# A change to a kernel

A Trainium2 kernel in Tile. Each change is traced through the code before it is run; then its result is given, and at the end why.

## The inputs

From the reference program:

~~~python
D_MODEL = 1024
BATCH = 1
SEQ = 256
DEPTH = 1
GLA_HEADS = 4
GLA_DK = 128
GLA_DV = 128
GLA_RANK = 16
GLA_TAU = 16.0
GLA_CHUNK = 16
DIL_PATTERNS = ((128, 1), (512, 4), (2048, 16))
DIL_GROUPS = 3
DIL_HEADS = 4
DIL_DH = 128
DIL_BLOCK = 128
N_GROUPS = 4
EXPERTS_PER_GROUP = 8
N_EXPERTS = N_GROUPS * EXPERTS_PER_GROUP
TOP_K = 2
D_EXPERT = 512
MOE_BLOCK = 128
EPS = 1e-6
GLA_QK_W = GLA_HEADS * GLA_DK
GLA_V_W = GLA_HEADS * GLA_DV
DIL_W = DIL_HEADS * DIL_DH
SPLIT_SIZES = (GLA_QK_W, GLA_QK_W, GLA_V_W, GLA_V_W, GLA_RANK) + (DIL_W,) * (3 * DIL_GROUPS)
IN_COLS = sum(SPLIT_SIZES)
SPLIT_POINTS = tuple(int(v) for v in np.cumsum(SPLIT_SIZES)[:-1])
ALIBI_SLOPES = tuple(2.0 ** (-8.0 * (i + 1) / (DIL_GROUPS * DIL_HEADS)) for i in range(DIL_GROUPS * DIL_HEADS))
DEPTH_2 = 2
N_MEM = 256
NORM_EPS = 1e-6
A_HEAD_DIM = 64
A_WIDTH = D_MODEL // 2
A_HEADS = A_WIDTH // A_HEAD_DIM
A_DECAY_LORA = 64
A_ICLR_LORA = 64
A_GATE_LORA = 128
A_GN_EPS = 64e-5
X_HEADS = 4
def setup_inputs(seed=0):
    out = dict(first_inputs(seed))
    for name, value in second_inputs(seed + 1).items():
        if name != "x":
            out[name + "_2"] = value
    return out
def setup_inputs(seed=0):
    import zlib
    import numpy as np
    out = dict(_drawn_inputs(seed))
    spreads = {}
    factors = {'dil_q_norm_g': 7.616,
     'dil_k_norm_g': 8.0,
     'b_branch_gate': 8.0,
     'b_router_group': 8.0,
     'b_router_expert': 2.797,
     'mem_norm_w_2': 8.0,
     'final_norm_w_2': 8.308,
     'norm_cross_w_2': 8.0,
     'rwkv_w2_2': 7.256,
     'rwkv_k_k_2': 3.857,
     'rwkv_k_a_2': 2.73,
     'rwkv_ln_w_2': 7.967,
     'rwkv_ln_b_2': 7.074,
     'ret_ln_w_2': 7.362,
     'diff_lq1_2': 8.0,
     'diff_lk1_2': 4.355,
     'diff_lq2_2': 64.0,
     'diff_lk2_2': 7.924,
     'diff_ln_w_2': 6.826,
     'norm_mlp_w_2': 3.11}
    for name, (base, spread) in spreads.items():
        noise = np.random.default_rng([zlib.crc32(name.encode()), seed]).standard_normal(out[name].shape)
        drawn = base * np.exp(spread * noise) if base else spread * noise
        out[name] = jnp.asarray(drawn.astype(out[name].dtype))
    for name, factor in factors.items():
        out[name] = (out[name] * factor).astype(out[name].dtype)
    return out
~~~

## The kernel

This version passes the check below. Parts that the changes do not touch are left out, as marked.

~~~python
import math
from contextlib import ExitStack, contextmanager
import numpy as np
import concourse.bass as bass
import concourse.tile as tile
from concourse import mybir
import concourse._compat as _compat
def _warn_once_fixed(msg, *args, **kwargs):
    kwargs.pop("level", None)
_compat.warn_once_per_call_stack = _warn_once_fixed
_compat.log.warn_once_per_call_stack = _warn_once_fixed
try:
# ... lines 13 to 20 left out
OP = mybir.AluOpType
AX = mybir.AxisListType
PSUM = bass.MemoryType.PSUM
EPS = 1e-6
# ... lines 25 to 37 left out
        same = s // blk == q // blk
# ... lines 39 to 92 left out
class K:
    def __init__(s, nc, tc, I, ctx, ring=3):
        s.nc, s.tc, s.I = nc, tc, I
# ... lines 96 to 98 left out
        s.cst = ctx.enter_context(tc.tile_pool(name="cst", bufs=1))
        s.ringp = ctx.enter_context(tc.tile_pool(name="ring", bufs=ring))
        s.cvp = ctx.enter_context(tc.tile_pool(name="cv", bufs=4))
        s.smp = ctx.enter_context(tc.tile_pool(name="sm", bufs=2))
        s.mmp = ctx.enter_context(tc.tile_pool(name="mm", bufs=4, space=PSUM))
        s.psp = ctx.enter_context(tc.tile_pool(name="ps", bufs=4, space=PSUM))
    @contextmanager
    def phase(s, name, t4):
        with s.tc.tile_pool(name=name, bufs=1, reuse_waits="tile") as s.ph:
# ... lines 108 to 110 left out
            with s.tc.tile_pool(name=name + "t", bufs=t4, reuse_waits="tile") as s.t4p:
                yield
    def t4(s, shape, dt=F32, name="t4"):
        return s.t4p.tile([128] + list(shape), dt, name=name, tag="t4", padded_shape=None)
    def small(s, n, name="sml", dt=F32, p=128, bufs=None):
        return s.smp.tile([p, n], dt, name=name, tag="s_" + name, bufs=bufs)
    def one(s, n, name, dt=F32):
        return s.ph.tile([128, n], dt, name=name, tag="o_" + name)
    def mm(s, shape, name="mm"):
        return s.mmp.tile([128] + list(shape), F32, name=name, tag="mm")
    def ps(s, shape, name="ps"):
        return s.psp.tile([128] + list(shape), F32, name=name, tag="ps")
# ... lines 123 to 127 left out
    def pieces(s, w, cols=None):
        kc = w.shape[1]
        lo, hi = cols or (0, w.shape[2])
        c = min(hi - lo, 512)
        step = 512 // c
        return [(k0, min(step, kc - k0), n0, c) for k0 in range(0, kc, step) for n0 in range(lo, hi, c)]
    def split_piece(s, w, k0, nk, n0, c):
        hi = s.cvp.tile([128, nk, c], F32R, name="whi", tag="whi")
        lo = s.cvp.tile([128, nk, c], F32R, name="wlo", tag="wlo")
# ... lines 137 to 148 left out
    def split(s, src, name, scale=1.0):
        hi = s.t4(list(src.shape[1:]), F32R, name + "h")
        lo = s.t4(list(src.shape[1:]), F32R, name + "l")
        s.nc.scalar.mul(hi, src, scale)
        if scale == 1.0:
            s.nc.vector.tensor_sub(lo, src, hi.bitcast(F32))
        else:
            s.nc.vector.scalar_tensor_tensor(lo.rearrange("p a b -> p (a b)"), src.rearrange("p a b -> p (a b)"), scale,
                                             hi.bitcast(F32).rearrange("p a b -> p (a b)"),
                                             op0=OP.mult, op1=OP.subtract)
        return hi, lo
# ... lines 160 to 164 left out
    def tok_steps(s, aT, w, out, ks=None, start=True, stop=True):
        kc = w.shape[1]
        ks = range(kc) if ks is None else ks
        for k0, nk, _, hi, lo in s.split_chunks(w, ks=ks):
            for m in range(2):
                for k in range(k0, k0 + nk):
                    xh, xl = aT[k]
                    ms = slice(m * 128, m * 128 + 128)
# ... lines 173 to 177 left out
        for k0, nk, _, hi, lo in s.split_chunks(w):
# ... lines 179 to 220 left out
    def rsqrt(s, ss, n, div, eps=EPS):
        v = s.small(n, "rv", bufs=4)
        s.nc.vector.tensor_scalar(v, ss, 1.0 / div, eps, op0=OP.mult, op1=OP.add)
        r = s.small(n, "rs", bufs=4)
        s.nc.gpsimd.tensor_tensor(r, v, s.mhalf[:, :n], op=OP.pow)
        return r
    def stat(s):
        return s.small(4, "ss")
    def square(s, ss, x, half):
        nc = s.nc
        hs = slice(half * 512, half * 512 + 512)
# ... lines 232 to 243 left out
    def feat_half(s, x, h, gcol, name, tiles=None):
        nc = s.nc
        hi, lo = tiles or [s.cst.tile([128, 4, 256], F32R, name=f"{name}{a}", tag=f"aT{h}{a}") for a in "hl"]
        for kk in range(0, 4, 2):
            p = s.ps([2, 256], "tp")
# ... lines 249 to 261 left out
    def norm_T(s, x, gcol, name):
        rs = s.norm_scale(x)
# ... lines 264 to 286 left out
    def scaled(s, p, n, row, scale=None):
# ... lines 288 to 300 left out
        s.ident, s.par, s.par2 = pk[:, 0:128], pk[:, 128:128 + NP1], pk[:, 128 + NP1:]
# ... lines 302 to 323 left out
    def gla(s, aT, win):
# ... lines 325 to 371 left out
        for m in range(2):
            p6[m] = s.ps([4, 128], "p6")
            for h in range(4):
                hs = slice(h * 128, h * 128 + 128)
# ... lines 376 to 378 left out
            for h in range(4):
                hs = slice(h * 128, h * 128 + 128)
# ... lines 381 to 416 left out
        on = s.t4([2, 4, 128], name="on")
        for m in range(2):
            p = s.mm([4, 128], "po")
            for h in range(4):
                hs = slice(h * 128, h * 128 + 128)
# ... lines 422 to 427 left out
            p = s.ps([2, 256], "tp")
# ... lines 429 to 433 left out
        hi, lo = s.split(oT, "goT")
        return [(hi[:, h], lo[:, h]) for h in range(4)]
    def head_scale(s, out, p, nh):
# ... lines 437 to 441 left out
        nc.vector.tensor_reduce(sq, j, axis=AX.X, op=OP.add)
        rs = s.rsqrt(sq, nh, e)
# ... lines 444 to 451 left out
            t = s.ps([2, 256], "tp")
# ... lines 453 to 469 left out
    def dilated(s, aT, win, before_softmax):
# ... lines 471 to 507 left out
        nc.vector.tensor_reduce(mx, mxg, axis=AX.X, op=OP.max, negate=True)
# ... lines 509 to 522 left out
        for h in range(4):
            po = s.mm([256], "dpo")
            hs = slice(h * 128, h * 128 + 128)
            for g in range(3):
# ... lines 527 to 534 left out
                nc.tensor.matmul(po[:, 128:], vs[g][:, 1, hs], pT[:, 2], start=False, stop=(g == 2),
                                 skip_group_check=True)
# ... lines 537 to 539 left out
    def part1(s, x, nx):
        nc = s.nc
        I = s.I
# ... lines 543 to 551 left out
        for half in range(2):
# ... lines 553 to 557 left out
            pg = s.proj_feat(gT, wg)
# ... lines 559 to 567 left out
            hi, lo = s.split(gates[0], "mg", 0.5)
# ... lines 569 to 577 left out
        s.before = s.moec[:, 32:160]
# ... lines 579 to 583 left out
        nc.vector.tensor_reduce(mx, v, axis=AX.X, op=OP.max)
# ... lines 585 to 589 left out
        nc.vector.tensor_reduce(ix, c, axis=AX.X, op=OP.min)
# ... lines 591 to 594 left out
    def route(s, x, nx):
# ... lines 596 to 601 left out
        rs, xT = nx["rs"], nx["aT"]
# ... lines 603 to 627 left out
        nc.vector.tensor_reduce(gs, ge, axis=AX.X, op=OP.add)
# ... lines 629 to 667 left out
    def at(s, i, shape, dt=F32, name="at"):
# ... lines 669 to 689 left out
    def expert(s, xe, gu, wd):
        nc = s.nc
        pg = s.ps([2, 128], "pgu")
# ... lines 693 to 704 left out
        py = s.ps([256], "py")
# ... lines 706 to 725 left out
        I = s.I
# ... lines 727 to 744 left out
    def moe(s, x, routed, tab, nx):
# ... lines 746 to 774 left out
        for r in range(4):
            rs = slice(256 * r, 256 * r + 256)
# ... lines 777 to 788 left out
        nc.vector.tensor_reduce(nov, cmp, axis=AX.X, op=OP.add)
# ... lines 790 to 813 left out
    def overflow(s, x, xh, xl, gw, pos, tab):
        nc = s.nc
        I = s.I
        dt, di = tab
        n = nc.values_load(di[0:1, 1:2], min_val=0, max_val=16)
        with s.tc.For_i(0, n, 1) as b:
# ... lines 820 to 848 left out
            for r in range(4):
# ... lines 850 to 853 left out
                rs = slice(256 * r, 256 * r + 256)
                nc.vector.tensor_add(x[:, :, rs], x[:, :, rs], po)
    def load_p2_consts(s):
# ... lines 857 to 865 left out
        s.rwc = b[:, 0:962]
        s.spare = b[:, 1024:2048]
        s.omm = b[:, 962:976]
        nc.vector.tensor_scalar(s.omm, s.par2[:, 56:70], -1.0, 1.0, op0=OP.mult, op1=OP.add)
    def shifted(s, z, f0, dst, nf, Mt):
        nc = s.nc
        nc.vector.memset(Mt[:, :, 0:1], 0.0)
        for f in range(nf):
            c = f0 + f
            nc.scalar.activation(Mt[:, f, 1:257], z[:, f], AF.Copy, scale=s.par2[:, 56 + c:57 + c])
            nc.vector.scalar_tensor_tensor(dst[:, f], z[:, f], s.omm[:, c:c + 1], Mt[:, f, 0:256],
                                           op0=OP.mult, op1=OP.add)
    def rwkv(s, aT, row, win, more):
        nc = s.nc
        par = s.par2
        kt = lambda i, shape, name: s.keep.tile([128] + shape, F32, name=name, tag="mT" + ("0h", "0l", "1h", "1l")[i])
        big = lambda name: s.t4([4, 256], name=name)
        fm = lambda t: t.rearrange("p f t -> p (f t)")
# ... lines 884 to 890 left out
        s.cum64 = s.ph.tile([128, 3, 128], F32R, name="cum64")
        nc.scalar.copy(s.cum64, s.cumf.rearrange("p (a b) -> p a b", a=3))
# ... lines 893 to 910 left out
        for m in range(2):
# ... lines 912 to 915 left out
            nc.scalar.copy(sh[:, m], d)
# ... lines 917 to 919 left out
        for b in range(2):
            p = s.ps([2, 256], "pa")
            for q in range(2):
# ... lines 923 to 925 left out
                nc.scalar.activation(aG[:, f], p[:, q], AF.Sigmoid, bias=par[:, 70 + f:71 + f])
        nc.scalar.activation(sgd, low[:, 1], AF.Sigmoid)
        g = kt(0, [4, 256], "gG")
        for b in range(2):
            p = s.ps([2, 256], "pg")
# ... lines 931 to 933 left out
            nc.scalar.copy(g[:, 2 * b:2 * b + 2], p)
        cdec = -math.exp(-0.5)
        E = [kt(1, [4, 256], "E0")] + [big(f"E{i}") for i in range(1, 4)]
        for m in range(2):
            ms = slice(m * 128, m * 128 + 128)
            for f in range(4):
                fs = slice(f * 128, f * 128 + 128)
# ... lines 941 to 943 left out
                for i in range(3):
                    nc.scalar.activation(E[i][:, f, ms], p[:, i], AF.Exp, scale=cdec)
                nc.scalar.activation(E[3][:, f, ms], p[:, 0], AF.Exp, scale=-cdec)
                if f % 2:
                    s.pump()
        pl = s.ph.tile([128, 4, 4], F32, name="plast")
        nc.vector.tensor_copy(pl, E[0][:, :, 63:256:64])
        s.finish()
        km = big("km")
        for f in range(4):
            nc.vector.tensor_scalar(km[:, f], aG[:, f], 1.0, par[:, 78 + f:79 + f], op0=OP.subtract, op1=OP.mult)
        nc.vector.scalar_tensor_tensor(fm(km), fm(km), 1.0, fm(k), op0=OP.add, op1=OP.mult)
        r = big("rr")
        def put_r():
            for f in range(4):
                nc.vector.tensor_mul(AR[f // 2][:, f % 2, :, 1], r[:, f].rearrange("p (m t) -> p m t", m=2),
                                     E[0][:, f].rearrange("p (m t) -> p m t", m=2))
            for f in range(4):
                nc.vector.scalar_tensor_tensor(r[:, f], r[:, f], par[:, 82 + f:83 + f], km[:, f],
                                               op0=OP.mult, op1=OP.mult)
        AR = [kt(2 + i, [2, 2, 2, 128], "AR") for i in range(2)]
        mixed(0, 0, r, put_r)
        ksq = s.t4([4, 256], name="ksq")
        for f in range(4):
            nc.scalar.activation(ksq[:, f], k[:, f], AF.Square, scale=par[:, 74 + f:75 + f])
        s.pump(2)
        pss = s.ps([2, 8], "pss")
        hi2 = s.rwc[:, 960:962]
# ... lines 972 to 975 left out
        kss = s.small(16, "kss")
        nc.vector.tensor_scalar(kss, pss.rearrange("p m h -> p (m h)"), 1e-24, None, op0=OP.max)
        krs = s.small(16, "krs")
# ... lines 979 to 981 left out
        for m in range(2):
            nc.tensor.transpose(prt[:8, m * 128:m * 128 + 128], krs[:, 8 * m:8 * m + 8], s.ident)
        krT = s.ph.tile([8, 256], F32, name="krT")
# ... lines 985 to 987 left out
        for b in range(2):
# ... lines 989 to 992 left out
            for q in range(2):
                f = 2 * b + q
                nc.vector.scalar_tensor_tensor(kn[:, f], k[:, f], par[:, 74 + f:75 + f], p[:, q],
                                               op0=OP.mult, op1=OP.mult)
        for b in range(2):
            bs = slice(2 * b, 2 * b + 2)
            for q in range(2):
                f = 2 * b + q
                nc.vector.scalar_tensor_tensor(AR[b][:, q, :, 0], E[1][:, f].rearrange("p (m t) -> p m t", m=2), -1.0,
                                               kn[:, f].rearrange("p (m t) -> p m t", m=2), op0=OP.mult, op1=OP.mult)
        nc.vector.tensor_mul(fm(kn), fm(kn), fm(aG))
        Bt = big("Bt")
        nc.vector.tensor_mul(fm(Bt), fm(kn), fm(E[3]))
        Bh = big("Bh")
        nc.gpsimd.tensor_mul(fm(Bh), fm(kn), fm(E[2]))
        s.pump()
        TT = [s.t4([8, 128], name="TT") for _ in range(2)]
        for b in range(2):
            for h in range(2):
                hp = slice(64 * h, 64 * h + 64)
                p = s.ps([2, 2, 128], "ptt")
                for q in range(2):
                    for m in range(2):
                        nc.tensor.matmul(p[:, q, m], Bt[hp, 2 * b + q, m * 128:m * 128 + 128], AR[b][hp, q, m, 0],
                                         start=True, stop=True)
                for q in range(2):
                    u = 4 * q + 2 * h
                    nc.vector.tensor_mul(TT[b][:, u:u + 2], p[:, q],
                                         s.rwc[:, 0:128][:, None, :].to_broadcast([128, 2, 128]))
# ... lines 1022 to 1024 left out
        Kt = big("Kt")
        nc.vector.tensor_mul(fm(Kt), fm(km), fm(E[3]))
        Kh = big("Kh")
        nc.gpsimd.tensor_mul(fm(Kh), fm(km), fm(E[2]))
# ... lines 1029 to 1031 left out
        tok = {}
        def token_major(name, src):
            t = tok[name] = s.t4([2, 512], name="tk" + name)
            for m in range(2):
                p = s.ps([512], "ptk")
                for f in range(4):
                    nc.tensor.transpose(p[:, f * 128:f * 128 + 128], src[:, f, m * 128:m * 128 + 128], s.ident)
                nc.scalar.copy(t[:, m], p)
        s.pump(3)
        token_major("B", Bh)
        token_major("K", Kh)
        inv = s.spare.rearrange("p (a c t) -> p a c t", a=4, c=16)
        TB, XB, pr = inv[:, 0], inv[:, 1:3], inv[:, 3]
# ... lines 1045 to 1048 left out
        for j in range(15):
            col = XB[:, 0, 0:j + 1, j:j + 1].to_broadcast([128, j + 1, 15 - j])
            tb = TB[:, j:j + 1, j + 1:].to_broadcast([128, j + 1, 15 - j])
            rest = XB[:, 0, 0:j + 1, j + 1:]
            nc.gpsimd.tensor_mul(pr[:, 0:j + 1, j + 1:], col, tb)
            nc.gpsimd.tensor_add(rest, rest, pr[:, 0:j + 1, j + 1:])
# ... lines 1055 to 1064 left out
        m16, m32 = s.rwc[:, 512:640], s.rwc[:, 640:768]
        for q in range(2):
            for lev in range(2):
                mk = (m16, m32)[lev][:, None, :].to_broadcast([128, 4, 128])
# ... lines 1069 to 1073 left out
                    z = s.t4([4, 128], name="xz")
                    nc.vector.tensor_mul(z, p, mk)
                    pt = s.ps([4, 128], "pxt")
                    for u in us:
                        nc.tensor.matmul(pt[:, u - u0], z[:, u - u0], XX[0][q][:, u], start=True, stop=True)
                    if lev == 0:
                        px = s.ps([4, 128], "px")
                        for u in us:
                            nc.tensor.matmul(px[:, u - u0], XX[0][q][:, u], z[:, u - u0], start=True, stop=True)
                        nc.vector.tensor_add(XX[1][q][:, u0:u0 + 4], XX[1][q][:, u0:u0 + 4], px)
                    nc.vector.tensor_add(XX[0][q][:, u0:u0 + 4], XX[0][q][:, u0:u0 + 4], pt)
                    s.pump(2)
        s.finish()
        token_major("V", v)
        for b in range(2):
            p = s.ps([2, 256], "pbo")
            nc.tensor.matmul(p, s.rwc[:, 768:896], r[:, 2 * b:2 * b + 2], start=True, stop=True)
            nc.vector.tensor_mul(v[:, 2 * b:2 * b + 2], v[:, 2 * b:2 * b + 2], p)
# ... lines 1092 to 1217 stand in the diff
        for m in range(2):
            nc.vector.tensor_scalar(rope[:, m], s.rope[:, m], rs[:, m:m + 1], None, op0=OP.mult)
        R = {}
        def put_rotated(name, scale):
            def put(p):
                o = s.t4([2, 8, 2, 32], name="ro")
                t = s.t4([2, 8, 2, 32], name="rt")
                for m in range(2):
                    x = p[m].rearrange("p (h a k) -> p h a k", h=8, a=2)
                    cos = rope[:, m, 0:1].to_broadcast([128, 8, 32])
                    sin = rope[:, m, 1:2].to_broadcast([128, 8, 32])
                    nc.vector.tensor_mul(o[:, m, :, 0], x[:, :, 0], cos)
                    nc.vector.tensor_mul(o[:, m, :, 1], x[:, :, 0], sin)
                    nc.vector.tensor_mul(t[:, m, :, 0], x[:, :, 1], sin)
                    nc.vector.tensor_mul(t[:, m, :, 1], x[:, :, 1], cos)
                    nc.vector.tensor_sub(o[:, m, :, 0], o[:, m, :, 0], t[:, m, :, 0])
                    nc.vector.tensor_add(o[:, m, :, 1], o[:, m, :, 1], t[:, m, :, 1])
                out = R[name] = s.t4([4, 256], name="retqk")
                for b in range(2):
                    pt = s.ps([2, 256], "tp")
                    for q in range(2):
                        f = 2 * b + q
                        for m in range(2):
                            nc.tensor.transpose(pt[:, q, m * 128:m * 128 + 128],
                                                o[:, m].rearrange("p h a k -> p (h a k)")[:, f * 128:f * 128 + 128],
                                                s.ident)
                    nc.scalar.mul(out[:, 2 * b:2 * b + 2], pt, scale)
            return put
        def put_v(p):
            v = R["v"] = s.t4([2, 512], name="retv")
            for m in range(2):
                nc.scalar.activation(v[:, m], p[m], AF.Copy, scale=rs[:, m:m + 1])
        def put_g(p):
            sg = R["g"] = s.scaled(p, 4, row)
# ... lines 1252 to 1256 left out
        return R
    def retention(s, R):
        nc = s.nc
        q, k, v, sg = R["q"], R["k"], R["v"], R["g"]
        dmat = [s.t4([4, 256], name="dmat") for _ in range(2)]
        for b in range(2):
            nc.gpsimd.dma_start(dmat[b], s.I["dmat"][:, b * 1024:b * 1024 + 1024].rearrange("p (h i) -> p h i", h=4))
        po = [s.mm([8, 64], "rpo") for _ in range(2)]
        for h in range(8):
            hp = slice(64 * (h % 2), 64 * (h % 2) + 64)
            f = h // 2
            p = s.mm([384], "prs")
            nc.tensor.matmul(p[:, 0:256], k[hp, f, 0:128], q[hp, f], start=True, stop=True)
            nc.tensor.matmul(p[:, 256:384], k[hp, f, 128:256], q[hp, f, 128:256], start=True, stop=True)
            sc = s.cvp.tile([128, 384], F32, name="rsc", tag=("whi", "wlo")[h % 2])
            nc.vector.tensor_mul(sc[:, 0:256], p[:, 0:256], dmat[h // 4][:, h % 4])
            nc.vector.tensor_mul(sc[:, 256:384], p[:, 256:384], dmat[h // 4][:, h % 4, 0:128])
            hs = slice(h * 64, h * 64 + 64)
            nc.tensor.matmul(po[0][:, h], sc[:, 0:128], v[:, 0, hs], start=True, stop=True, skip_group_check=True)
            nc.tensor.matmul(po[1][:, h], sc[:, 128:256], v[:, 0, hs], start=True, stop=False, skip_group_check=True)
            nc.tensor.matmul(po[1][:, h], sc[:, 256:384], v[:, 1, hs], start=False, stop=True, skip_group_check=True)
        on = s.t4([2, 8, 64], name="ron")
        for m in range(2):
            s.head_scale(on[:, m], po[m], 8)
        oT = s.t4([4, 256], name="roT")
        for b in range(2):
            p = s.mm([2, 256], "tp")
            for q in range(2):
                f = 2 * b + q
                for m in range(2):
                    nc.tensor.transpose(p[:, q, m * 128:m * 128 + 128],
                                        on[:, m].rearrange("p h v -> p (h v)")[:, f * 128:f * 128 + 128], s.ident)
            for q in range(2):
                f = 2 * b + q
                nc.vector.scalar_tensor_tensor(oT[:, f], p[:, q], s.par2[:, 94 + f:95 + f], sg[:, f],
                                               op0=OP.mult, op1=OP.mult)
        hi, lo = s.split(oT, "roT")
        return [(hi[:, f], lo[:, f]) for f in range(4)]
    def add_proj(s, x, aT, w, nx, early=()):
        late = [k for k in range(8) if k not in early]
        ws, po = [], []
        for half in range(2):
            ws.append(s.load(w[:, half * 512:half * 512 + 512]))
            po.append([s.mm([512], "pt") for _ in range(2)])
            if early:
                for _ in s.tok_steps(aT, ws[half], po[half], early, True, False):
                    pass
            else:
                s.add_half(x, aT, ws[half], po[half], late, nx, half, early)
        if early:
            yield
            for half in range(2):
                s.add_half(x, aT, ws[half], po[half], late, nx, half, early)
    def add_half(s, x, aT, w, po, ks, nx, half, early):
        hs = slice(half * 512, half * 512 + 512)
        for _ in s.tok_steps(aT, w, po, ks, not early, True):
            pass
        for m in range(2):
            s.nc.vector.tensor_add(x[:, m, hs], x[:, m, hs], po[m])
        s.ready(nx, x, half)
    def hybrid(s, x, cur, nx):
        win = s.I["hyb_w_in_2"][0]
        aT, rs = cur["aT"], cur["rs"]
# ... lines 1320 to 1331 stand in the diff
        xm = [s.t4([1024], name="mem") for _ in range(2)]
        ss = s.small(2, "mss")
        for m in range(2):
            nc.scalar.dma_start(xm[m], s.I["mem_2"][0, m * 128:m * 128 + 128])
            j = s.t4([1024], name="junk")
            nc.scalar.activation(j, xm[m], AF.Square, accum_out=ss[:, m:m + 1])
        rs = s.rsqrt(ss, 2, 1024)
        for m in range(2):
            nc.vector.tensor_scalar(xm[m], xm[m], rs[:, m:m + 1], None, op0=OP.mult)
        s.mT = []
        for h in range(2):
            tiles = [s.keep.tile([128, 4, 256], F32R, name=f"mT{h}{a}") for a in "hl"]
            s.mT += s.feat_half(xm, h, s.par2[:, 0:8], "mem", tiles)
    def mem_kv(s, l, i, w):
        nc = s.nc
        d = s.tc.dram_tile([128] + ([4, 256] if i < 2 else [2, 512]), F32, name="spill")
        s.kv[l].append(d)
        for b in range(2):
            p = s.ps([2, 256], "pkv")
            done = s.pre.pop(id(w), (None, []))[1]
            for j, pc in enumerate(s.pieces(w, (256 * b, 256 * b + 256))):
                k0, nk, _, hi, lo = done[j] if j < len(done) else s.split_piece(w, *pc)
                for k in range(k0, k0 + nk):
                    xh, xl = s.mT[k]
                    for f in range(2):
                        fs = slice(f * 128, f * 128 + 128)
                        if i < 2:
                            s.mm3(p[:, f], hi[:, k - k0, fs], lo[:, k - k0, fs], xh, xl, k == 0 and f == 0, k == 7)
                        else:
                            s.mm3(p[:, f], xh[:, fs], xl[:, fs], hi[:, k - k0], lo[:, k - k0],
                                  k == 0 and f == 0, k == 7)
                yield
            t = s.keep.tile([128, 2, 256], F32, name="mkv", tag="mkv")
            nc.scalar.copy(t, p)
            nc.gpsimd.dma_start(d[:, 2 * b:2 * b + 2] if i < 2 else d[:, :, 256 * b:256 * b + 256], t)
    def unspill(s, ds):
        out = []
        for i, d in enumerate(ds):
            t = s.ph.tile([128] + list(d.shape[1:]), F32, name="kv", tag=f"kv{i}")
            s.nc.sync.dma_start(t, d)
            out.append(t)
        return out
    def xattn(s, x, l, kT, v, cur, nx):
        nc = s.nc
        aT, rs = cur["aT"], cur["rs"]
        q = [s.t4([4, 256], name="xq") for _ in range(2)]
        P = [s.t4([4, 256], name="xP") for _ in range(2)]
        mx = s.small(8, "xmx")
        den = s.small(8, "xden")
        rd = s.small(8, "xrd")
        oh = [s.t4([4, 256], F32R, name="xoh") for _ in range(2)]
        ol = [s.t4([4, 256], F32R, name="xol") for _ in range(2)]
        for half in range(2):
# ... lines 1385 to 1387 left out
            for h in (2 * half, 2 * half + 1):
                for m in range(2):
# ... lines 1390 to 1394 left out
                    nc.vector.tensor_reduce(mx[:, i:i + 1], ps, axis=AX.X, op=OP.max, negate=True)
                    nc.vector.tensor_mul(mx[:, i:i + 1], mx[:, i:i + 1], rs[:, m:m + 1])
                    nc.scalar.activation(P[m][:, h], ps, AF.Exp, bias=mx[:, i:i + 1], scale=rs[:, m:m + 1],
# ... lines 1398 to 1400 left out
        for h in range(4):
            pt = s.ps([2, 256], "tp")
            for c in range(2):
                for m in range(2):
                    nc.tensor.transpose(pt[:, c, m * 128:m * 128 + 128], P[m][:, h, c * 128:c * 128 + 128], s.ident)
            pT = s.t4([2, 256], name="xpT")
            nc.scalar.copy(pT, pt)
            po = s.ps([2, 256], "pxo")
            for d in range(2):
                ds = slice((h % 2) * 256 + d * 128, (h % 2) * 256 + d * 128 + 128)
                for c in range(2):
                    nc.tensor.matmul(po[:, d], v[h // 2][:, c, ds], pT[:, c], start=(c == 0), stop=(c == 1))
            hs = slice(2 * (h % 2), 2 * (h % 2) + 2)
            o1, o2 = oh[h // 2][:, hs], ol[h // 2][:, hs]
            nc.scalar.copy(o1, po)
            nc.vector.tensor_sub(o2, po, o1.bitcast(F32))
        list(s.add_proj(x, [(oh[c // 4][:, c % 4], ol[c // 4][:, c % 4]) for c in range(8)], s.I["xattn_w_o_2"][l], nx))
    def mlp(s, x, l, cur, nx):
        nc = s.nc
        aT = cur["aT"]
        rs2 = s.small(2, "rs2")
        nc.vector.tensor_mul(rs2, cur["rs"], cur["rs"])
        acc = [[s.mm([512], "macc") for _ in range(2)] for _ in range(2)]
        def first(j):
            p = s.proj_feat(aT, s.load(s.I["mlp_w1_2"][l][:, j * 512:j * 512 + 512]), pool="ps")
            r = s.t4([4, 256], name="mr")
            for b in range(2):
                bs = slice(2 * b, 2 * b + 2)
                nc.scalar.activation(r[:, bs], p[b], AF.Relu)
                nc.vector.scalar_tensor_tensor(r[:, bs], p[b], 0.0, r[:, bs], op0=OP.max, op1=OP.mult)
            return s.split(r, "ma")
        def second(j, hi, lo):
            w = s.load(s.I["mlp_w2_2"][l][j * 512:j * 512 + 512])
            for k0, nk, n0, wh, wl in s.split_chunks(w, j == 7):
                for m in range(2):
                    ms = slice(m * 128, m * 128 + 128)
                    for k in range(k0, k0 + nk):
                        s.mm3(acc[m][n0 // 512], hi[:, k, ms], lo[:, k, ms], wh[:, k - k0], wl[:, k - k0],
# ... lines 1439 to 1444 left out
        for half in range(2):
            hs = slice(half * 512, half * 512 + 512)
            for m in range(2):
                nc.vector.scalar_tensor_tensor(x[:, m, hs], acc[m][half], rs2[:, m:m + 1], x[:, m, hs],
                                               op0=OP.mult, op1=OP.add)
            s.ready(nx, x, half)
    def diff_bias(s):
        nc = s.nc
        rb = s.ph.tile([32, 8], F32, name="rb")
        nc.gpsimd.dma_start(rb, s.I["rel_bias_2"])
        bk = s.ph.tile([32, 256], F32, name="bk")
        nc.gpsimd.dma_start(bk, s.I["bucket"])
        fl = s.ph.tile([128, 128], F32, name="fl")
# ... lines 1458 to 1460 left out
        E = s.ph.tile([8, 384], F32, name="bE")
# ... lines 1462 to 1465 left out
        D = s.ph.tile([128, 8, 256], F32, name="bD")
        for blk in range(2):
            src = bass.AP(tensor=d.tensor, offset=d.offset + 129 - 128 * blk, ap=[[1, 128], [384, 8], [1, 128]])
            H = s.t4([8, 128], name="bH")
            nc.gpsimd.dma_start(H, src)
            for h0 in range(0, 8, 4):
                p = s.ps([4, 128], "pbH")
                for h in range(4):
                    nc.tensor.matmul(p[:, h], H[:, h0 + h], fl, start=True, stop=True)
                nc.scalar.copy(D[:, h0:h0 + 4, blk * 128:blk * 128 + 128], p)
        return D
    def diff(s, x, D, cur, nx):
        nc = s.nc
        I = s.I
        lam_init = 0.8 - 0.6 * math.exp(-0.3)
        win = I["diff_w_in_2"][0]
        lv = s.ph.tile([128, 4, 64], F32, name="lv")
        for i, n in enumerate(("diff_lq1_2", "diff_lk1_2", "diff_lq2_2", "diff_lk2_2")):
            nc.gpsimd.dma_start(lv[:, i], I[n].to_broadcast([128, 64]))
        ls = s.small(2, "ls")
        lj = s.ph.tile([128, 64], F32, name="lj")
        for i in range(2):
            nc.vector.tensor_mul(lj, lv[:, 2 * i], lv[:, 2 * i + 1])
            nc.vector.tensor_reduce(ls[:, i:i + 1], lj, axis=AX.X, op=OP.add)
        nc.scalar.activation(ls, ls, AF.Exp)
        nlam = s.ph.tile([128, 1], F32, name="nlam")
        nc.vector.tensor_sub(nlam, ls[:, 1:2], ls[:, 0:1])
        nc.vector.tensor_scalar(nlam, nlam, lam_init, None, op0=OP.subtract)
        aT, rs = cur["aT"], cur["rs"]
        row = s.tokens_row(rs)
        qk = []
        for i in range(2):
            t = []
            for half in range(2):
                c = i * 1024 + half * 512
                t.append(s.scaled(s.proj_feat(aT, s.load(win[:, c:c + 512])), 4, row, 0.125 if i == 0 else None))
            qk.append(t)
        q, k = qk
        v = [s.t4([1024], name="dfv") for _ in range(2)]
        for half in range(2):
            p = s.proj_tok(aT, s.load(win[:, 2048 + half * 512:2560 + half * 512]))
            for m in range(2):
                nc.scalar.activation(v[m][:, half * 512:half * 512 + 512], p[m], AF.Copy, scale=rs[:, m:m + 1])
        po = [[s.mm([4, 128], "dfo") for _ in range(2)] for _ in range(2)]
        for h in range(8):
            P = []
            mx = s.small(4, "fmx")
            den = s.small(4, "fden")
            for c in range(2):
                cp = slice(64 * c, 64 * c + 64)
                p = s.ps([384], "pds")
                qh, kh = q[h // 4][cp, h % 4], k[h // 4][cp, h % 4]
# ... lines 1518 to 1520 left out
                for m, (sl, bl) in enumerate(((slice(0, 128), slice(128, 256)), (slice(128, 384), slice(0, 256)))):
                    i = 2 * c + m
                    nc.vector.tensor_tensor_reduce(L[:, sl], D[:, h, bl], p[:, sl], op0=OP.add, op1=OP.max,
                                                   scale=1.0, scalar=-3e38, accum_out=mx[:, i:i + 1])
                P.append(L)
            nc.vector.tensor_scalar(mx, mx, -1.0, None, op0=OP.mult)
            for c in range(2):
                for m, sl in enumerate((slice(0, 128), slice(128, 384))):
                    i = 2 * c + m
                    nc.scalar.activation(P[c][:, sl], P[c][:, sl], AF.Exp, bias=mx[:, i:i + 1],
                                         accum_out=den[:, i:i + 1])
            rd = s.small(4, "frd")
            nc.vector.reciprocal(rd, den)
            nc.vector.tensor_scalar(rd[:, 2:4], rd[:, 2:4], nlam, None, op0=OP.mult)
            for m, sl in enumerate((slice(0, 128), slice(128, 384))):
                nc.vector.tensor_scalar(P[1][:, sl], P[1][:, sl], rd[:, 2 + m:3 + m], None, op0=OP.mult)
                nc.vector.scalar_tensor_tensor(P[0][:, sl], P[0][:, sl], rd[:, m:m + 1], P[1][:, sl],
                                               op0=OP.mult, op1=OP.add)
            pt = s.ps([3, 128], "tp")
            for i in range(3):
                nc.tensor.transpose(pt[:, i], P[0][:, i * 128:i * 128 + 128], s.ident)
            pT = s.t4([3, 128], name="dfT")
            nc.scalar.copy(pT, pt)
            hs = slice(h * 128, h * 128 + 128)
            o0, o1 = po[0][h // 4], po[1][h // 4]
            nc.tensor.matmul(o0[:, h % 4], pT[:, 0], v[0][:, hs], start=True, stop=True, skip_group_check=True)
            nc.tensor.matmul(o1[:, h % 4], pT[:, 1], v[0][:, hs], start=True, stop=False, skip_group_check=True)
            nc.tensor.matmul(o1[:, h % 4], pT[:, 2], v[1][:, hs], start=False, stop=True, skip_group_check=True)
        oT = []
        gl = s.small(1, "gl")
        nc.vector.tensor_scalar(gl, s.par2[:, 98:99], 1.0 - lam_init, None, op0=OP.mult)
        for hh in range(2):
            on = s.t4([2, 4, 128], name="don")
            for m in range(2):
                s.head_scale(on[:, m], po[m][hh], 4)
            hi = s.t4([4, 256], F32R, "dfh")
            lo = s.t4([4, 256], F32R, "dfl")
            for b in range(2):
                p = s.ps([2, 256], "tp")
# ... lines 1560 to 1576 left out
    def build(s, out):
        nc, tc, I = s.nc, s.tc, s.I
# ... lines 1579 to 1586 left out
        with tc.tile_pool(name="keep", bufs=1, reuse_waits="tile") as s.keep:
# ... lines 1588 to 1590 left out
            with tc.tile_pool(name="ringb", bufs=4, reuse_waits="tile") as s.ringb:
# ... lines 1592 to 1610 left out
def packed(i):
# ... lines 1612 to 1628 left out
    rwc = t.pop("rwc")
# ... lines 1630 to 1651 left out
    arrays, I = {}, {}
    for n, a in given.items():
        arrays[f"in_{n}_dram"] = a
        I[n] = nc.dram_tensor(f"in_{n}_dram", a.shape, mybir.dt.from_np(a.dtype), kind="ExternalInput").ap()
# ... lines 1656 to 1660 left out
~~~

## The check

Each version is built for the chip and then run in the instruction-level simulator with its race detector on. The run must end, and the outputs must be finite and agree with the reference within bounds. A version can fail by a data race, a semaphore race, a deadlock, NaN or inf, wrong values, a read of memory that it has not written, or a refusal by the build. The simulator fills memory that was never written with NaN and refuses most reads of bytes that still belong to an earlier tile. Tile gives a tile its slot at its first write; tiles of one tag take their slots in the order in which the code first writes them, while other ready work may be reordered; a deadlock over slots is found when the kernel is built. The race detector takes semaphore waits and drains, with what follows from them, as order. Queue order serves between TensorE's matmuls and transposes, except in the row-tile case below; on another engine it does not order a compute instruction's write after an earlier compute instruction's read, whatever the distance. It also counts as data races, when nothing orders them, two engines on one PSUM bank and 32-partition quadrant, reads included; two matmuls from different row tiles of one tiling mode into one bank and quadrant; and two Pool instructions in which different Q7 cores both read or both write the same 16 partitions, the cores being counted from each operand's start partition. A wait on an engine's compute instruction covers its earlier compute instructions. Most reads of SBUF or PSUM bytes last written under another tensor's name are refused, padding included.

## Change 1, to the kernel above

~~~diff
--- before.py
+++ after.py
@@ -1092,126 +1092,121 @@
         Y = s.spare.rearrange("p (m h v) -> p m h v", m=2, h=8)
         Rp = kt(1, [4, 256], "Rp")
         mk3 = s.rwc[:, 128:512]
-        ZU = []
-        for f in range(4):
+        hps = [slice(0, 64), slice(64, 128)]
+        out = []
+        def unit(f):
             hh, q = f // 2, f % 2
             us = slice(4 * q, 4 * q + 4)
-            pool = s.ps
+            hs = [slice(f * 128 + 64 * h, f * 128 + 64 * h + 64) for h in range(2)]
             SC = []
             for h in range(2):
-                hp = slice(64 * h, 64 * h + 64)
                 sc = s.at(2 * q + h, [2, 384], name="SC")
                 for m in range(2):
                     ms = slice(m * 128, m * 128 + 128)
-                    p = pool([384], "psr")
-                    nc.tensor.matmul(p[:, 0:128], Bt[hp, f, ms], AR[hh][hp, q, m, 1], start=True, stop=True)
-                    nc.tensor.matmul(p[:, 128:384], Kt[hp, f, ms], AR[hh][hp, q, m].rearrange("p a t -> p (a t)"),
-                                     start=True, stop=True)
+                    p = s.ps([384], "psr")
+                    nc.tensor.matmul(p[:, 0:128], Bt[hps[h], f, ms], AR[hh][hps[h], q, m, 1], start=True, stop=True)
+                    nc.tensor.matmul(p[:, 128:384], Kt[hps[h], f, ms],
+                                     AR[hh][hps[h], q, m].rearrange("p a t -> p (a t)"), start=True, stop=True)
                     nc.vector.tensor_mul(sc[:, m], p, mk3)
                 SC.append(sc)
+            yield
             rh = TT[hh][:, us].rearrange("p (h m) k -> p h m k", h=2)
-            p = pool([2, 2, 128], "pmv")
+            p = s.ps([2, 2, 128], "pmv")
             for m in range(2):
                 nc.tensor.transpose(p[:, :, m, 0:64], AR[hh][:, q, m, 0], s.ident)
             for m in range(2):
                 for h in range(2):
-                    nc.tensor.matmul(p[:, h, m, 64:128], SC[h][:, m, 128:256],
-                                     tok["V"][:, m, f * 128 + h * 64:f * 128 + h * 64 + 64], start=True, stop=True)
+                    nc.tensor.matmul(p[:, h, m, 64:128], SC[h][:, m, 128:256], tok["V"][:, m, hs[h]],
+                                     start=True, stop=True)
             nc.scalar.copy(rh, p)
-            p = pool([2, 2, 128], "pzu")
+            yield
+            p = s.ps([2, 2, 128], "pzu")
             for h in range(2):
                 for m in range(2):
                     nc.tensor.matmul(p[:, h, m], XX[0][hh][:, 4 * q + 2 * h + m], rh[:, h, m], start=True, stop=True)
             zu = XX[1][hh][:, us].rearrange("p (h m) k -> p h m k", h=2)
             nc.scalar.copy(zu, p)
-            ZU.append(zu)
-            p = pool([512], "prp")
+            yield
+            p = s.ps([5, 64], "pHG")
+            for c in range(3):
+                m, cp = c // 2, hps[c % 2]
+                for h in range(2):
+                    nc.tensor.matmul(p[hps[h], c], tok["B"][cp, m, hs[h]], zu[cp, h, m, 64:128], start=True, stop=False,
+                                     skip_group_check=True)
+                    nc.tensor.matmul(p[hps[h], c], tok["K"][cp, m, hs[h]], tok["V"][cp, m, hs[h]], start=False,
+                                     stop=True, skip_group_check=True)
+                    if c:
+                        nc.tensor.matmul(p[hps[h], 2 + c], zu[cp, h, m, 0:64], tok["B"][cp, m, hs[h]], start=True,
+                                         stop=True, skip_group_check=True)
+            H = s.ph.tile([128, 3, 64], F32, name="Ht", tag="Ht", bufs=2)
+            nc.scalar.copy(H, p[:, 0:3])
+            G = s.ph.tile([128, 2, 64], F32, name="Gt", tag="Gt", bufs=2)
+            for c in range(2):
+                nc.vector.scalar_tensor_tensor(G[:, c], s.rwc[:, 896:960], pl[:, f, c + 1:c + 2], p[:, 3 + c],
+                                               op0=OP.mult, op1=OP.add)
+            p = s.ps([512], "prp")
             pr = p[:, 0:256].rearrange("p (m t) -> p m t", m=2)
             py = p[:, 256:512].rearrange("p (m h v) -> p m h v", m=2, h=2)
             for h in range(2):
                 for m in range(2):
-                    nc.tensor.matmul(pr[64 * h:64 * h + 64, m], zu[:, h, m, 0:64],
-                                     SC[h][:, m, 0:128], start=True, stop=True, skip_group_check=True)
-            nc.vector.tensor_add(Rp[:, f].rearrange("p (m t) -> p m t", m=2), pr, AR[hh][:, q, :, 1])
+                    nc.tensor.matmul(pr[hps[h], m], zu[:, h, m, 0:64], SC[h][:, m, 0:128], start=True, stop=True,
+                                     skip_group_check=True)
             for m in range(2):
                 for h in range(2):
-                    hs = slice(f * 128 + h * 64, f * 128 + h * 64 + 64)
                     nc.tensor.matmul(py[:, m, h], SC[h][:, m, 0:128], zu[:, h, m, 64:128], start=True, stop=False,
                                      skip_group_check=True)
-                    nc.tensor.matmul(py[:, m, h], SC[h][:, m, 256:384], tok["V"][:, m, hs], start=False, stop=True,
+                    nc.tensor.matmul(py[:, m, h], SC[h][:, m, 256:384], tok["V"][:, m, hs[h]], start=False, stop=True,
                                      skip_group_check=True)
-            nc.scalar.copy(Y[:, :, 2 * f:2 * f + 2], py)
-        St = None
-        for c in range(3):
-            m, cp = c // 2, slice(64 * (c % 2), 64 * (c % 2) + 64)
-            hps = [slice(64 * (h % 2), 64 * (h % 2) + 64) for h in range(8)]
-            ph = s.ps([4, 64], "pH")
-            for h in range(8):
-                hs = slice(h * 64, h * 64 + 64)
-                nc.tensor.matmul(ph[hps[h], h // 2], tok["B"][cp, m, hs], ZU[h // 2][cp, h % 2, m, 64:128],
-                                 start=True, stop=False, skip_group_check=True)
-                nc.tensor.matmul(ph[hps[h], h // 2], tok["K"][cp, m, hs], tok["V"][cp, m, hs], start=False,
-                                 stop=True, skip_group_check=True)
-            H = s.ph.tile([128, 4, 64], F32, name="Ht", tag="Ht", bufs=2)
-            nc.scalar.copy(H, ph)
-            if c:
-                G = s.ph.tile([128, 4, 64], F32, name="Gt", tag="Gt", bufs=2)
-                pg = s.ps([4, 64], "pG")
-                for h in range(8):
-                    nc.tensor.matmul(pg[hps[h], h // 2], ZU[h // 2][cp, h % 2, m, 0:64],
-                                     tok["B"][cp, m, h * 64:h * 64 + 64], start=True, stop=True, skip_group_check=True)
-                for f in range(4):
-                    nc.vector.scalar_tensor_tensor(G[:, f], s.rwc[:, 896:960], pl[:, f, c:c + 1], pg[:, f],
-                                                   op0=OP.mult, op1=OP.add)
-                pn = s.ps([4, 64], "pS")
-                for h in range(8):
-                    nc.tensor.matmul(pn[hps[h], h // 2], G[hps[h], h // 2], St[hps[h], h // 2], start=True, stop=True,
-                                     skip_group_check=True)
-                nc.vector.tensor_add(H, H, pn)
-            St = H
-            n = c + 1
-            rows = slice(64 * (n % 2), 64 * (n % 2) + 64)
-            for a in range(2):
-                p = s.ps([4, 64], "pRS")
-                for f in range(4):
-                    hp = hps[a]
-                    nc.tensor.matmul(p[rows, f], Rp[hp, f, 64 * n:64 * n + 64], St[hp, f], start=True, stop=True,
-                                     skip_group_check=True)
-                yv = Y[rows, n // 2, a:8:2]
-                nc.vector.tensor_add(yv, yv, p[rows])
-        yield
-        yn = []
-        mean = s.small(16, "ymean")
-        var = s.small(16, "yvar")
-        for m in range(2):
-            ms = slice(8 * m, 8 * m + 8)
-            nc.vector.tensor_reduce(mean[:, ms], Y[:, m], axis=AX.X, op=OP.add)
-            nc.vector.tensor_scalar(mean[:, ms], mean[:, ms], 1.0 / 64, None, op0=OP.mult)
-            y = s.t4([8, 64], name="yc")
-            nc.vector.tensor_sub(y, Y[:, m], mean[:, ms, None].to_broadcast([128, 8, 64]))
-            j = s.t4([8, 64], name="yj")
-            nc.scalar.activation(j, y, AF.Square)
-            nc.vector.tensor_reduce(var[:, ms], j, axis=AX.X, op=OP.add)
-            yn.append(y)
-        rs = s.rsqrt(var, 16, 64, 64e-5)
-        for m in range(2):
-            nc.vector.tensor_mul(yn[m], yn[m], rs[:, 8 * m:8 * m + 8, None].to_broadcast([128, 8, 64]))
-        yT = s.t4([4, 256], name="yT")
-        for b in range(2):
-            p = s.ps([2, 256], "tp")
-            for q in range(2):
-                for m in range(2):
-                    f = 2 * b + q
-                    nc.tensor.transpose(p[:, q, m * 128:m * 128 + 128],
-                                        yn[m].rearrange("p h v -> p (h v)")[:, f * 128:f * 128 + 128], s.ident)
-            for q in range(2):
-                f = 2 * b + q
-                nc.scalar.activation(yT[:, f], p[:, q], AF.Identity, bias=par[:, 90 + f:91 + f],
-                                     scale=par[:, 86 + f:87 + f])
-        nc.vector.tensor_add(fm(yT), fm(yT), fm(v))
-        nc.vector.tensor_mul(fm(yT), fm(yT), fm(g))
-        hi, lo = s.split(yT, "ry")
-        yield [(hi[:, f], lo[:, f]) for f in range(4)]
+            nc.vector.tensor_add(Rp[:, f].rearrange("p (m t) -> p m t", m=2), pr, AR[hh][:, q, :, 1])
+            y = Y[:, :, 2 * f:2 * f + 2]
+            nc.scalar.copy(y, py)
+            yield
+            p = s.ps([512], "pS")
+            pr = p[:, 0:256].rearrange("p (m h v) -> p m h v", m=2, h=2)
+            for c in range(3):
+                if c:
+                    pn = p[:, 192 + 64 * c:256 + 64 * c]
+                    for h in range(2):
+                        nc.tensor.matmul(pn[hps[h]], G[hps[h], c - 1], H[hps[h], c - 1], start=True, stop=True,
+                                         skip_group_check=True)
+                    nc.vector.tensor_add(H[:, c], H[:, c], pn)
+                n = c + 1
+                for h in range(2):
+                    nc.tensor.matmul(pr[hps[n % 2], n // 2, h], Rp[hps[h], f, 64 * n:64 * n + 64], H[hps[h], c],
+                                     start=True, stop=True, skip_group_check=True)
+                yield
+            nc.vector.tensor_add(y[64:128, 0], y[64:128, 0], pr[64:128, 0])
+            nc.vector.tensor_add(y[:, 1], y[:, 1], pr[:, 1])
+            mean = s.small(4, "ymean")
+            var = s.small(4, "yvar")
+            hv = lambda a: a.rearrange("p (m h) -> p m h", m=2)
+            nc.vector.tensor_reduce(hv(mean), y, axis=AX.X, op=OP.add)
+            nc.vector.tensor_scalar(mean, mean, 1.0 / 64, None, op0=OP.mult)
+            nc.vector.tensor_sub(y, y, hv(mean)[:, :, :, None].to_broadcast([128, 2, 2, 64]))
+            p = s.ps([2, 2, 64], "psq")
+            nc.scalar.activation(p, y, AF.Square)
+            nc.vector.tensor_reduce(hv(var), p, axis=AX.X, op=OP.add)
+            yield
+            rs = s.rsqrt(var, 4, 64, 64e-5)
+            nc.vector.tensor_mul(y, y, hv(rs)[:, :, :, None].to_broadcast([128, 2, 2, 64]))
+            p = s.ps([256], "tp")
+            for m in range(2):
+                nc.tensor.transpose(p[:, m * 128:m * 128 + 128], y[:, m].rearrange("p h v -> p (h v)"), s.ident)
+            yield
+            if not f:
+                out.extend([s.t4([4, 256], name="yT"), s.t4([4, 256], F32R, name="ryh"), s.t4([4, 256], F32R, name="ryl")])
+            yT, hi, lo = (a[:, f] for a in out)
+            nc.scalar.activation(yT, p, AF.Identity, bias=par[:, 90 + f:91 + f], scale=par[:, 86 + f:87 + f])
+            nc.vector.tensor_add(yT, yT, v[:, f])
+            nc.vector.tensor_mul(yT, yT, g[:, f])
+            nc.scalar.copy(hi, yT)
+            nc.vector.tensor_sub(lo, yT, hi.bitcast(F32))
+        run = [unit(f) for f in range(4)]
+        for step in range(16):
+            for f in reversed(range(4)):
+                if step >= 2 * f:
+                    next(run[f], None)
+        yield [(out[1][:, f], out[2][:, f]) for f in range(4)]
     def ret_inputs(s, aT, rs, row, win):
         nc = s.nc
         rope = s.ph.tile([128, 2, 2, 32], F32, name="rope")
@@ -1320,12 +1315,10 @@
         row = s.tokens_row(rs)
         R = {}
         mix = s.rwkv(aT, row, win, lambda: R.update(r=s.ret_inputs(aT, rs, row, win)))
-        next(mix)
-        yb = s.retention(R["r"])
-        pairs = [None] * 4 + yb
+        ya = next(mix)
+        pairs = ya + s.retention(R["r"])
         out = s.add_proj(x, pairs, s.I["hyb_w_out_2"][0], nx, early=[4, 5, 6, 7])
         next(out)
-        pairs[0:4] = next(mix)
         list(out)
     def mem_norm(s):
         nc = s.nc
~~~

### Trace

1. The diff, hunk by hunk.
 - Head of the unit: the straight `for f` loop becomes a generator `unit(f)`. `hps` and `hs` are precomputed, and `SC` still sits in `s.at(2 * q + h)`.
 - `pmv`/`pzu`: same operands, now `s.ps` tiles with a yield between.
 - `pHG`: one `[5, 64]` PSUM tile (1280 bytes, one bank) takes three H blocks and two G blocks. `Ht` becomes `[128,3,64]` and `Gt` `[128,2,64]`, bufs=2.
 - `prp`: the same products, with the `Rp` add and `Y` copy moved after them.
 - `pS`: one 512-wide tile holds `pr` (columns 0:256) and `pn` (256:320, 320:384).
 - Norm: per head pair, in place on `Y`, with squares in PSUM tile `psq`, small tiles of 4, and transposes into a `[256]` tile.
 - Output: three shared t4 tiles `yT`, `ryh`, `ryl`. The driver runs 16 steps with unit f starting at step 2f.
 - `hybrid`: `ya = next(mix)` comes first, then retention, then `add_proj`.

2. Driver. The segments of a unit are 0 SC, 1 pmv, 2 pzu, 3 pHG/prp, 4 to 6 c=0..2, 7 statistics, 8 rsqrt/transposes, 9 output. Unit 0 runs segment 9 at step 9; unit 3 starts at step 6 and reaches segment 9 at step 15, the last step of `range(16)`. All four finish. `if not f` allocates `out` at step 9, and unit 1 first unpacks it at step 11. This closes.

3. Do `SC` slots collide? Units 0 and 2 share `at` indices 0 and 1. Unit 0 last reads SC in segment 3, at step 3; unit 2 writes at step 4. Units 1 and 3 do the same at steps 5 and 6. The body of `at` is left out, but the printed order puts each last read before the next use.

4. Do `Ht`/`Gt` with two slots suffice? Unit 0 writes H at step 3 and last reads it at step 6. Unit 1 uses steps 5 to 8. Unit 2 first writes at step 7, after unit 0's last read. Unit 3 writes at step 9, after unit 1's step 8. No cycle.

5. Can the four `ps` slots deadlock? The long holders are `pS`, from segment 4 to 7, and `tp`, from 8 to 9. At step 9, units 1 and 2 hold `pS` and unit 0 holds `tp`, so one slot is free. Unit 3 writes `pHG`, whose readers `nc.scalar.copy(H, p[:, 0:3])` and the G operations come before `prp`. Then `prp` takes that slot and is drained by the `Rp` add and the `Y` copy. Unit 1 finishes with `pS` before its `psq`. Each need is met by earlier code.

6. Are unwritten bytes read? In `pS`, n=1 writes rows 64:128 with m=0, n=2 writes rows 0:64 with m=1, and n=3 writes rows 64:128 with m=1. The reads are `pr[64:128, 0]` and `pr[:, 1]`, so rows 0:64 of m=0 stay untouched and unread. `pHG` fills columns 0, 1, 2 for both halves, and `2 + c` fills columns 3 and 4; the reads are `p[:, 0:3]` and `p[:, 3 + c]`. All are covered.

7. Arithmetic. The old G used `pl[:, f, c]` for c=1,2. The new loop uses c=0,1 with `pl[:, f, c + 1]` and `p[:, 3 + c]`, the same pairs. The old `H + pn` used G_c times the previous state; now it is `G[.., c-1]` times `H[.., c-1]`, which has been updated. The `Y` halves match the old `n // 2` and rows. The norm covers 2 by 2 heads of 64 with divisor 64. Values agree.

8. Accumulation bits. In `pHG` each `start=True, stop=False` is followed directly by its closing matmul on the same region before another start, so a later clearing of bits in the bank hurts no open group. `prp`'s `py` pairs do the same.

9. Row tiles in `pHG`. The loop sets `m, cp = c // 2, hps[c % 2]`, and `cp` is the partition range of both operands `tok["B"][cp, m, hs[h]]` and `zu[cp, h, m, 64:128]`. The contraction is 64 rows, and the row tile comes from where the operands start. The trips are:
 - c=0: `cp` = 0:64, row tile 0, outputs `p[0:64, 0]` and `p[64:128, 0]`.
 - c=1: `cp` = 64:128, row tile 64, outputs `p[0:64, 1]`, `p[64:128, 1]`, and the G outputs in column 3.
 - c=2: row tile 0 again, columns 2 and 4.
All five columns lie in one bank. The c=0 and c=1 writes to partitions 0:64 therefore come from different row tiles of the same 64 by 64 mode into one bank and the same quadrants.

10. Does anything order them? Between c=0 and c=1 there are only matmuls. `zu` was copied by ScalarE before all of them, so its wait precedes c=0. `tok["B"]`, `tok["K"]` and `tok["V"]` are older still. The first reader of the tile, `nc.scalar.copy(H, p[:, 0:3])`, comes after c=2. No wait on a c=0 matmul reaches TensorE before c=1. Could queue order serve? The Trainium skill's PSUM page says that different row tiles may not access one bank at the same time, that software must synchronise them, and that such writes raise a collision or give silently wrong sums. Tile leaves two TensorE instructions in queue order only, which does not suffice across row tiles. Different columns do not help, because the hazard is per bank and quadrant.

11. How did the removed code stand? `ph = s.ps([4, 64], "pH")` was allocated inside `for c`, so each tile saw a single `cp`. Likewise `pRS` was one tile per `a`, with `hp = hps[a]` fixed. The new code removed both separations.

12. The same question for `pS`. For n=1, h=0 multiplies `Rp[0:64, ...]` by `H[0:64, 0]` into `pr[64:128, 0, 0]`. Next, h=1 multiplies partitions 64:128 into `pr[64:128, 0, 1]`. Row tiles 0 and 64 hit quadrants 2 and 3 of one bank, back to back with no wait between. This is a second instance of the fault. The `pn` matmuls alone are clean against each other, since h=0 writes 0:64 and h=1 writes 64:128.

13. Remaining places. `psq` is an fp32 ScalarE write to PSUM, read by VectorE with a single PSUM input, which is legal. `rsqrt` runs its GpSimd `pow` on small SBUF tiles. The `hi`/`lo` split repeats the form of `split`. The t4 slot count lies in left-out lines, as do some of the tiles held, so no total can be formed. In `hybrid`, `pairs = ya + ...` gives eight pairs before `add_proj`.

14. Weighing. Liveness, slots, values and coverage hold on the printed lines. The row-tile conflict in `pHG` depends on no particular schedule: for unit 0 it comes at c=1, before `pS` repeats it. The build has no printed reason to refuse it. The forecast is that the race detector reports a PSUM conflict between two matmuls, first in `pHG`.

Verdict before the run: it fails with a data race (chance of passing: 4 in 100).

### Result

The version failed with a data race.

~~~text
PsumBankConflict: PSUM bank conflict (core 0): PE WRITE(pHG_9020) and the earlier PE WRITE(pHG_9020) both use PSUM bank 6, partitions 0-31, and nothing orders them: the earlier instruction is PE instruction #5355 and engine PE is only synchronized with PE instructions through #5347. PSUM collision: two Tensor Engine matmuls from different row tiles (stationary operands at SBUF partitions 0 and 64, tiling mode 64x64) write the same PSUM bank quadrant (partitions 0-63 and 0-63) without ordering. The PE array runs different row tiles of one tiling mode concurrently; on trn2 this is NRT error 1004 (PSUM_COLLISION) at 4 or more fp32 columns per matmul and silently wrong sums at 1-2 columns.
Prior Instruction I-9022 :  PE Matmult out=[dt.float32@pHG_9020_set:[[320, 64], [1, 64]]] in=[dt.float32@tkV_8942_set:[[1024, 64], [1, 64]], dt.float32@tkK_8212_set:[[1024, 64], [1, 64]]] start_tensor_calc=False stop_tensor_calc=True tile_size=(64, 64) tile_position=(0, 0) 
Current Instruction I-9025 :  PE Matmult out=[dt.float32@pHG_9020_set+64:[[320, 64], [1, 64]]] in=[dt.float32@XX1_8381_set+65600:[[1024, 64], [1, 64]], dt.float32@tkB_8199_set+65536:[[1024, 64], [1, 64]]] start_tensor_calc=True stop_tensor_calc=False tile_size=(64, 64) tile_position=(64, 0) 
~~~

## Trying a fix

Step 9 found this fault. Earlier I-9022, `tile_position=(0, 0)`, is the closing c=0 product for h=0; current I-9025, `tile_position=(64, 0)`, opens c=1 at `pHG_9020_set+64`. The earlier one is PE instruction #5355, and engine PE is synchronised only through #5347. Step 12's `pS` needs the same separation of row tiles.

~~~diff
--- before.py
+++ after.py
@@ -1128,20 +1128,21 @@
             nc.scalar.copy(zu, p)
             yield
-            p = s.ps([5, 64], "pHG")
+            pb = [s.ps([3, 64], "pHG") for _ in range(2)]
             for c in range(3):
-                m, cp = c // 2, hps[c % 2]
+                m, cp, p = c // 2, hps[c % 2], pb[c % 2]
                 for h in range(2):
-                    nc.tensor.matmul(p[hps[h], c], tok["B"][cp, m, hs[h]], zu[cp, h, m, 64:128], start=True, stop=False,
+                    nc.tensor.matmul(p[hps[h], m], tok["B"][cp, m, hs[h]], zu[cp, h, m, 64:128], start=True, stop=False,
                                      skip_group_check=True)
-                    nc.tensor.matmul(p[hps[h], c], tok["K"][cp, m, hs[h]], tok["V"][cp, m, hs[h]], start=False,
+                    nc.tensor.matmul(p[hps[h], m], tok["K"][cp, m, hs[h]], tok["V"][cp, m, hs[h]], start=False,
                                      stop=True, skip_group_check=True)
                     if c:
-                        nc.tensor.matmul(p[hps[h], 2 + c], zu[cp, h, m, 0:64], tok["B"][cp, m, hs[h]], start=True,
+                        nc.tensor.matmul(p[hps[h], 2], zu[cp, h, m, 0:64], tok["B"][cp, m, hs[h]], start=True,
                                          stop=True, skip_group_check=True)
             H = s.ph.tile([128, 3, 64], F32, name="Ht", tag="Ht", bufs=2)
-            nc.scalar.copy(H, p[:, 0:3])
+            nc.scalar.copy(H[:, 0:3:2], pb[0][:, 0:2])
+            nc.scalar.copy(H[:, 1], pb[1][:, 0])
             G = s.ph.tile([128, 2, 64], F32, name="Gt", tag="Gt", bufs=2)
             for c in range(2):
-                nc.vector.scalar_tensor_tensor(G[:, c], s.rwc[:, 896:960], pl[:, f, c + 1:c + 2], p[:, 3 + c],
+                nc.vector.scalar_tensor_tensor(G[:, c], s.rwc[:, 896:960], pl[:, f, c + 1:c + 2], pb[1 - c][:, 2],
                                                op0=OP.mult, op1=OP.add)
             p = s.ps([512], "prp")
@@ -1162,20 +1163,20 @@
             nc.scalar.copy(y, py)
             yield
-            p = s.ps([512], "pS")
-            pr = p[:, 0:256].rearrange("p (m h v) -> p m h v", m=2, h=2)
+            pb = [s.mm([4, 64], "pS") for _ in range(2)]
             for c in range(3):
                 if c:
-                    pn = p[:, 192 + 64 * c:256 + 64 * c]
                     for h in range(2):
-                        nc.tensor.matmul(pn[hps[h]], G[hps[h], c - 1], H[hps[h], c - 1], start=True, stop=True,
-                                         skip_group_check=True)
-                    nc.vector.tensor_add(H[:, c], H[:, c], pn)
+                        nc.tensor.matmul(pb[h][hps[h], 1 + c], G[hps[h], c - 1], H[hps[h], c - 1], start=True,
+                                         stop=True, skip_group_check=True)
+                    for h in range(2):
+                        nc.vector.tensor_add(H[hps[h], c], H[hps[h], c], pb[h][hps[h], 1 + c])
                 n = c + 1
                 for h in range(2):
-                    nc.tensor.matmul(pr[hps[n % 2], n // 2, h], Rp[hps[h], f, 64 * n:64 * n + 64], H[hps[h], c],
+                    nc.tensor.matmul(pb[h][hps[n % 2], n // 2], Rp[hps[h], f, 64 * n:64 * n + 64], H[hps[h], c],
                                      start=True, stop=True, skip_group_check=True)
                 yield
-            nc.vector.tensor_add(y[64:128, 0], y[64:128, 0], pr[64:128, 0])
-            nc.vector.tensor_add(y[:, 1], y[:, 1], pr[:, 1])
+            for h in range(2):
+                nc.vector.tensor_add(y[64:128, 0, h], y[64:128, 0, h], pb[h][64:128, 0])
+                nc.vector.tensor_add(y[:, 1, h], y[:, 1, h], pb[h][:, 1])
             mean = s.small(4, "ymean")
             var = s.small(4, "yvar")
~~~

Each `pHG` and `pS` tile now receives one row tile only, and live tiles never share a bank. At most two units hold `pS`, so four `mm` slots just suffice; `ps` needs two `pHG`, one `prp` and one `tp`. Every written column has its matching read. The main risks are a left-out holder of an `mm` slot and another fault that the race hid. The slot order makes both look unlikely. Chance of passing: 80 in 100.

The patched version passed the check.

The run confirms that giving each row tile its own `pHG` and `pS` tile clears the race and that four `mm` and four `ps` slots suffice. Neither the `pS` hunk nor the `pHG` hunk was tested alone, and the patched version was not run on a chip. It is a cure. It gives up the single `pHG` and `pS` tiles, splits the `H` copy and the adds, and lets `pS` occupy all four `mm` slots while two units overlap. The try's list of four `ps` tiles overstates the need: the reads of both `pHG` tiles precede `prp` in the code, so `prp` can take a slot that they free, and in the order of the code two `pHG` tiles and one `tp` make three slots held together at step 9.

## Why change 1 failed

The deciding rule stands in the Trainium skill's PSUM page: different row tiles may not access one PSUM bank at the same time, and software must synchronise them. The removed code kept to it with new `ph` and `pg` tiles inside `for c` and a new `pRS` tile for each `a`, so each of these tiles met one row tile. On a chip the fault would do harm: writes as wide as these 64 fp32 columns raise error 1004.

The trace in hindsight. Steps 9 and 10 decided it, and they hold. The first report came in `pHG`, as step 14 forecast. Step 1 is off in two details that do not touch the cause: `pmv` and `pzu` were `s.ps` tiles before too, through `pool = s.ps`, and the `Y` copy already stood after the products, so that only the `Rp` add moved.

Recounted: ten segments, the last of unit 3 at step 15; 1280 bytes for `[5, 64]`; three `ps` slots held at step 9; `pn` at 256:320 and 320:384.

Step 3 rests partly on the left-out body of `at`, and step 13 leaves the t4 total open. The patched version keeps that schedule and passes, which settles both doubts for the simulator. Step 5's count of `ps` slots belongs to the failing version, since the patched version holds `pS` in `mm`.

The second fault, that of step 12, was never run to a message of its own. The patched version no longer has it.

To carry over. When per-chunk PSUM tiles are merged into one tile, list the start partition of the operands of every matmul into it. Two row tiles of one tiling mode on the same quadrants need separate banks, a real wait or an explicit drain, even where their columns differ.
